# A change to a kernel

A Trainium2 kernel in raw Bass for eight cores. Each change is traced through the code before it is run; then its result is given, and at the end why.

## The inputs

From the reference program:

~~~python
D_MODEL = 1024
BATCH = 2
SEQ = 8192
DEPTH = 1
HEAD_DIM = 128
ATT_HEADS = 4
DILATED_PAIRS = ((128, 1), (512, 4), (2048, 16))
N_DIL_GROUPS = len(DILATED_PAIRS)
Q_W = N_DIL_GROUPS * ATT_HEADS * HEAD_DIM
KV_W = ATT_HEADS * HEAD_DIM
POOL_WINDOWS = (2, 4, 8, 16)
N_POOL_GROUPS = len(POOL_WINDOWS)
POOL_GROUP_DIM = 128
POOL_W = N_POOL_GROUPS * POOL_GROUP_DIM
MIX_W = KV_W + POOL_W
IN_W = Q_W + 2 * KV_W + POOL_W
BLOCK = 128
ROT_DIM = HEAD_DIM // 4
ROT_HALF = ROT_DIM // 2
ROPE_THETA = 500000.0
N_MEM = 256
X_HEADS = 4
X_W = X_HEADS * HEAD_DIM
D_FF = ((8 * D_MODEL // 3 + 255) // 256) * 256
EPS = 1e-6
NEG_INF = -1e30
kernel_name = "hybrid_pool_dilated_attn_block"
def setup_inputs(seed: int = 0) -> dict:
    key = jax.random.key(seed)
    ks = jax.random.split(key, 24)
    f32 = jnp.float32
    def w(k, shape, fan_in):
        return jax.random.normal(k, shape, f32) * (fan_in ** -0.5)
    def gain(k, shape):
        return 1.0 + 0.02 * jax.random.normal(k, shape, f32)
    x = jax.random.normal(ks[0], (BATCH, SEQ, D_MODEL), f32)
    mem = jax.random.normal(ks[1], (BATCH, N_MEM, D_MODEL), f32)
    offset = jax.random.randint(ks[2], (BATCH, 1), 0, 4096, dtype=jnp.int32)
    positions = jnp.arange(SEQ, dtype=jnp.int32)[None, :] + offset
    return {
        "x": x,
        "mem": mem,
        "positions": positions,
        "mix_norm_g": gain(ks[3], (DEPTH, D_MODEL)),
        "w_in": w(ks[4], (DEPTH, D_MODEL, IN_W), D_MODEL),
        "q_norm_g": gain(ks[5], (DEPTH, HEAD_DIM)),
        "k_norm_g": gain(ks[6], (DEPTH, HEAD_DIM)),
        "pool_w": w(ks[7], (DEPTH, N_POOL_GROUPS, POOL_GROUP_DIM, POOL_GROUP_DIM), POOL_GROUP_DIM),
        "pool_scale": gain(ks[8], (DEPTH, POOL_W)),
        "w_out": w(ks[9], (DEPTH, MIX_W, D_MODEL), MIX_W),
        "cross_norm_g": gain(ks[10], (DEPTH, D_MODEL)),
        "mem_norm_g": gain(ks[11], (DEPTH, D_MODEL)),
        "w_cq": w(ks[12], (DEPTH, D_MODEL, X_W), D_MODEL),
        "w_ckv": w(ks[13], (DEPTH, D_MODEL, 2 * X_W), D_MODEL),
        "cq_norm_g": gain(ks[14], (DEPTH, HEAD_DIM)),
        "ck_norm_g": gain(ks[15], (DEPTH, HEAD_DIM)),
        "w_co": w(ks[16], (DEPTH, X_W, D_MODEL), X_W),
        "ffn_norm_g": gain(ks[17], (DEPTH, D_MODEL)),
        "w_gate_up": w(ks[18], (DEPTH, D_MODEL, 2 * D_FF), D_MODEL),
        "w_down": w(ks[19], (DEPTH, D_FF, D_MODEL), D_FF),
    }
~~~

## The kernel

This version passes the check below. Parts that the changes do not touch are left out, as marked.

~~~python
import contextlib
import numpy as np
import concourse.bass as bass
import concourse.mybir as mybir
from concourse.bass_utils import run_bass_kernel_spmd
F32 = mybir.dt.float32
BF16 = mybir.dt.bfloat16
I32 = mybir.dt.int32
AF = mybir.ActivationFunctionType
ALU = mybir.AluOpType
N_CORES = 8
TOK = 2048
# ... lines 13 to 24 left out
NB = 5
# ... lines 26 to 58 left out
def build_program():
# ... lines 60 to 84 left out
    with es:
        arena = es.enter_context(nc.sbuf_tensor("arena", [128, ARENA_BYTES // 4], F32))
        psall = es.enter_context(nc.psum_tensor("psall", [128, 8 * 512], F32))
        psb = [psall[:, i * 512:(i + 1) * 512] for i in range(8)]
# ... lines 89 to 126 left out
        Z = 181 * KB + 256
# ... lines 128 to 166 left out
        hnh = [view(140 * KB + i * 8 * KB, 8 * 512, BF16) for i in range(2)]
        ACT_AT = [116 + 2 * f for f in range(12)] + [92 + 2 * f for f in range(8)] + [108, 110]
        actv = [view(ACT_AT[f] * KB, 1024, BF16) for f in range(22)]
        wgu = [view(Z, 4096, BF16), view(Z + 8 * KB, 4096, BF16)]
        wdn = [view(12 * KB, 22 * 256, BF16), view(164 * KB, 22 * 256, BF16)]
        sgb = [view(Z + 16 * KB + i * 2 * KB, 512, F32) for i in range(2)]
# ... lines 173 to 189 left out
        d_gu = [sem(f"d_gu{i}") for i in range(2)]
        d_dn = [sem(f"d_dn{i}") for i in range(2)]
        d_out = [sem(f"d_out{i}") for i in range(3)]
        p_gram, p_unit, p_tr, p_conv, p_pmm = (sem("p_" + n) for n in ("gram", "unit", "tr", "conv", "pmm"))
        p_s, p_pv, p_op, p_rms = (sem("p_" + n) for n in ("s", "pv", "op", "rms"))
        p_kc, p_kcs, p_vc, p_qc, p_qcs = (sem("p_" + n) for n in ("kc", "kcs", "vc", "qc", "qcs"))
        p_cs, p_cpv, p_co, p_g, p_u, p_dn = (sem("p_" + n) for n in ("cs", "cpv", "co", "g", "u", "dn"))
        a_sin, a_wsc, a_rr, a_sq, a_rq, a_v = (sem("a_" + n) for n in ("sin", "wsc", "rr", "sq", "rq", "v"))
        a_xsq, a_u, a_dst, a_pooled, a_qcopy, a_exp, a_den = (sem("a_" + n) for n in ("xsq", "u", "dst", "pooled", "qcopy", "exp", "den"))
        a_rsq, a_rsd, a_kcsq, a_kcd, a_vc = (sem("a_" + n) for n in ("rsq", "rsd", "kcsq", "kcd", "vc"))
        a_qcsq, a_qcd, a_cexp, a_crd, a_silu = (sem("a_" + n) for n in ("qcsq", "qcd", "cexp", "crd", "silu"))
        v_ones, v_eps, v_ang, v_cqs, v_gk, v_wsc = (sem("v_" + n) for n in ("ones", "eps", "ang", "cqs", "gk", "wsc"))
        v_poolw, v_ms, v_ssq, v_qs, v_tcopy = (sem("v_" + n) for n in ("poolw", "ms", "ssq", "qs", "tcopy"))
        v_mask, v_fin, v_oadd, v_norm = (sem("v_" + n) for n in ("mask", "fin", "oadd", "norm"))
        v_kc, v_qc, v_oc, v_cadd, v_act, v_out = (sem("v_" + n) for n in ("kc", "qc", "oc", "cadd", "act", "out"))
# ... lines 205 to 220 left out
        def s_place(h, r4, g):
# ... lines 222 to 240 left out
            else:
                for k in [1, 3, 5, 7, 9, 11, 13, 15, 2, 4, 6, 8, 10, 12, 14, 0, 16]:
# ... lines 243 to 246 left out
                    elif k == 0:
                        pc = 512 + 448
                    elif k == 16:
                        pc = 512 + 480
                    else:
                        pc = 512 + (k // 2 - 1) * 64
                    c0 = 1920 + 128 * k
                    out.append((pc, 4 * n, kt[:, c0:c0 + 128],
# ... lines 255 to 260 stand in the diff
            c = {"k": 0, "v": 1, "u": 2, "q0": 3, "q1": 4, "q2": 5}[kind]
            first = {"k": 0, "v": 0, "u": 15}.get(kind, 16)
            if i >= NB:
                pk, pT = UNITS[i - NB]
                if pk == "v":
                    t.wait_ge(a_v, pT + 1)
                elif pk == "u":
# ... lines 268 to 271 left out
            for kc in range(8):
# ... lines 273 to 276 left out
                mm = t.matmul(psb[i % NB], lhsT=xs(T, kc), rhs=wch[c][:, kc * 512:(kc + 1) * 512], start=kc == 0, stop=kc == 7)
            mm.then_inc(p_unit, 1)
        def pe_gram(t, T):
# ... lines 280 to 282 left out
            for kc in range(8):
                mm = t.matmul(psb[7][:, 0:128], lhsT=xs(T, kc), rhs=xs(T, kc), start=kc == 0, stop=kc == 7)
            mm.then_inc(p_gram, 1)
        def pe_trs(t, p):
# ... lines 287 to 292 left out
            for h in range(4 * len(pair_units(p))):
                mm = t.transpose(out=pb[:, h * 128:(h + 1) * 128], in_=qs[p % 3][:, h * 128:(h + 1) * 128], identity=ident)
            mm.then_inc(p_tr, 1)
        def pe_conv(t, T):
# ... lines 297 to 305 left out
            for g in range(4):
# ... lines 307 to 309 left out
                mm = t.matmul(ap2(psb[7], g * 128, [[8, 16]]), lhsT=ust[ip][:, g * 128:(g + 1) * 128], rhs=Bedge[:, g * 16:(g + 1) * 16],
                              start=False, stop=not first)
                if first:
                    mm = t.matmul(ap2(psb[7], g * 128, [[8, 16]]), lhsT=ust[i][:, g * 128:(g + 1) * 128],
                                  rhs=Bedge[:, 64 + g * 16:64 + (g + 1) * 16], start=False, stop=True)
            mm.then_inc(p_conv, 1)
        def pe_pmm(t, T):
            t.wait_ge(a_dst, T - 15)
            if T == 16:
                t.wait_ge(v_poolw, 1)
            for g in range(4):
                mm = t.matmul(psb[7][:, g * 128:(g + 1) * 128], lhsT=poolw[:, g * 128:(g + 1) * 128],
                              rhs=dst[T % 2][:, g * 128:(g + 1) * 128], start=True, stop=True)
            mm.then_inc(p_pmm, 1)
        def pe_scores(t, u):
# ... lines 325 to 332 left out
            for (pc, n, kst, qmv, _, _) in s_place(h, r4, g):
                b = sb + pc // 512
                mm = t.matmul(psb[b][:, pc % 512: pc % 512 + n], lhsT=kst, rhs=qmv, start=True, stop=True)
# ... lines 336 to 363 left out
        def pe_rms(t, j, width=512):
            if j > 0:
                t.wait_ge(a_rsd, 2 * j - 1)
            for k in range(8):
                t.wait_ge(a_rsq, 8 * j + k + 1)
                mm = t.matmul(psb[7][:, 0:width], lhsT=ones, rhs=rsq[k][:, 0:width], start=k == 0, stop=k == 7)
            mm.then_inc(p_rms, 1)
        def pe_op(t, n):
# ... lines 372 to 378 left out
            for kc in range(8):
# ... lines 380 to 382 left out
                mm = t.matmul(psb[n % 2], lhsT=wout[:, kc * 1024 + oc * 128: kc * 1024 + oc * 128 + 128], rhs=src,
                              start=kc == 0, stop=kc == 7)
            mm.then_inc(p_op, 1)
        def pe_kc(t, hh):
            if hh >= 2:
                t.wait_ge(v_kc, hh - 1)
            for kc in range(8):
# ... lines 390 to 393 left out
                mm = t.matmul(psb[2 + hh % 2][:, 0:256], lhsT=wckv[:, kc * 1024 + hh * 128: kc * 1024 + hh * 128 + 128],
# ... lines 395 to 401 left out
        def pe_vc(t, mt):
            for kc in range(8):
                mm = t.matmul(psb[5 + mt], lhsT=memn[:, kc * 256 + mt * 128: kc * 256 + mt * 128 + 128],
                              rhs=wckv[:, kc * 1024 + 512: kc * 1024 + 1024], start=kc == 0, stop=kc == 7)
            mm.then_inc(p_vc, 1)
        def pe_qc(t, i):
# ... lines 408 to 414 left out
            for kc in range(8):
# ... lines 416 to 419 left out
                mm = t.matmul(psb[2 + i % 2], lhsT=wcq[:, kc * 512 + hh * 128: kc * 512 + hh * 128 + 128],
                              rhs=hn[b % 2][:, kc * 512:(kc + 1) * 512], start=kc == 0, stop=kc == 7)
            mm.then_inc(p_qc, 1)
        def pe_qcs(t, i):
            t.wait_ge(a_qcsq, i + 1)
            t.wait_ge(a_qcd, 2 * i - 1) if i >= 1 else t.wait_ge(a_kcd, 7)
            t.matmul(psb[4], lhsT=ones, rhs=sqb[i % 2], start=True, stop=True).then_inc(p_qcs, 1)
        def pe_cs(t, k):
            b, hh, mt = k // 8, k // 2 % 4, k % 2
            if hh == 0:
                t.wait_ge(v_qc, 4 * b + 3 + mt)
            else:
                t.wait_ge(v_qc, 4 * b + hh + 1)
                t.wait_ge(a_cexp, k - 1)
            t.matmul(psb[2 + mt], lhsT=kcT[:, hh * 256 + mt * 128: hh * 256 + mt * 128 + 128],
                     rhs=qcT[b % 2][:, hh * 512:(hh + 1) * 512], start=True, stop=True).then_inc(p_cs, 1)
        def pe_cpv(t, k):
            hh, mt = k // 2 % 4, k % 2
            if k < 2:
                t.wait_ge(a_vc, 2)
            elif mt == 0:
                t.wait_ge(v_oc, k // 2)
            t.wait_ge(a_cexp, k + 1)
            t.matmul(psb[5], lhsT=vc[:, mt * 512 + hh * 128: mt * 512 + hh * 128 + 128], rhs=Pc[k % 6], start=mt == 0, stop=mt == 1)
            t.matmul(psb[6], lhsT=ones, rhs=Pc[k % 6], start=mt == 0, stop=mt == 1).then_inc(p_cpv, 1)
        def pe_co(t, n):
# ... lines 446 to 448 left out
            else:
                t.wait_ge(v_cadd, n - 1)
            if n == 0:
                t.wait_ge(d_wco, 16)
            for kc in range(4):
                if oc == 0:
                    t.wait_ge(v_oc, 4 * b + kc + 1)
# ... lines 456 to 461 stand in the diff
                pe_gram(t, T)
                pe_unit(t, "k", T)
                if T > 3:
                    pe_unit(t, "v", T)
                if T >= 2:
                    pe_trs(t, T - 2)
                if T == 3:
                    for tv in range(4):
                        pe_unit(t, "v", tv)
            for T in range(16, 32):
                if T < 18:
                    pe_gram(t, T)
                pe_unit(t, "v", T)
                pe_unit(t, "q0", T)
                pe_trs(t, 14 if T == 16 else pair_no("q0", T - 1))
                if 16 <= T - 1 < 28:
                    pe_conv(t, T - 1)
                pe_unit(t, "q1", T)
                if 16 <= T - 1 < 28:
                    pe_pmm(t, T - 1)
                pe_unit(t, "q2", T)
                pe_trs(t, 15 if T == 16 else pair_no("k", T - 1))
                pe_unit(t, "k", T)
                if T < 31:
                    for tu in u_list(T):
                        pe_unit(t, "u", tu)
            pe_unit(t, "u", 28)
            pe_unit(t, "u", 29)
# ... lines 490 to 688 stand in the diff
                    for ol in range(2):
                        for t2 in range(2):
                            if on >= 2:
                                t.wait_ge(v_out, on - 1)
                            if idx == 0 and ol == 0:
                                t.wait_ge(v_act, 44 * half + 42 + t2 + 1)
                            for f in range(22):
                                mm = t.matmul(psb[4 + on % 2], lhsT=wdn[wi][:, f * 256 + ol * 128: f * 256 + ol * 128 + 128],
                                              rhs=actv[f][:, t2 * 512:(t2 + 1) * 512], start=f == 0, stop=f == 21)
                            mm.then_inc(p_dn, 1)
                            on += 1
                            if half == 0 and idx in (1, 2) and (ol, t2) == (0, 1):
                                pe_rms(t, 6 + idx)
# ... lines 702 to 740 left out
        def act_u(a, T):
            a.wait_ge(p_unit, UN["u", T] + 1)
            if T - 2 >= 16:
                a.wait_ge(p_conv, T - 17)
            a.activation(out=ust[T % 3], in_=psb[UN["u", T] % NB], func=AF.Copy, scale=st(RR, T % 4)).then_inc(a_u, 1)
# ... lines 746 to 762 left out
        def act_qcopy(a, p):
# ... lines 764 to 771 left out
        def act_dst(a, T):
            a.wait_ge(p_conv, T - 15)
            if T >= 18:
                a.wait_ge(p_pmm, T - 17)
            a.activation(out=dst[T % 2], in_=psb[7], func=AF.Copy).then_inc(a_dst, 1)
        def act_pooled(a, T):
            a.wait_ge(p_pmm, T - 15)
            if T == 16:
                a.wait_ge(v_poolw, 1)
                a.wait_ge(a_sin, 3)
            a.activation(out=ap2(pooled, (T - 16) * 8, [[2048, 4], [128, 16], [1, 8]]),
                         in_=ap2(psb[7], 0, [[128, 4], [8, 16], [1, 8]]), func=AF.Copy).then_inc(a_pooled, 1)
        def act_exp(a, u):
            sb = 2 * (u % 2)
            a.wait_ge(p_s, u + 1)
            if u >= 4:
                a.wait_ge(p_pv, u - 3)
            a.activation(out=Pt[u % 4], in_=psall[:, sb * 512:(sb + 2) * 512], func=AF.Exp).then_inc(a_exp, 1)
# ... lines 790 to 800 left out
        def act_rsd(a, j, width=512):
            a.wait_ge(p_rms, j + 1)
            if j >= 1:
                a.wait_ge(v_norm, 8 * j)
            a.activation(out=rsd[:, 0:width], in_=psb[7][:, 0:width], func=AF.Ln, bias=col(C_EPS), scale=1.0 / D).then_inc(a_rsd, 1)
            a.wait_ge(a_rsd, 2 * j + 1)
            a.activation(out=rsd[:, 0:width], in_=rsd[:, 0:width], func=AF.Exp, scale=-0.5).then_inc(a_rsd, 1)
# ... lines 808 to 812 left out
        def act_hsq(a, j, tb, hf):
            if j < 5:
                a.wait_ge(v_oadd, 8 * tb + 4 * hf + 4)
            else:
                a.wait_ge(v_cadd, 8 * tb + 4 * hf + 4)
            for k in range(4 * hf, 4 * hf + 4):
                act_rsq(a, j, k, hv(k, tb))
# ... lines 820 to 824 left out
        def act_kcd(a, hh):
            a.wait_ge(p_kcs, hh + 1)
            if hh >= 2:
                a.wait_ge(v_kc, hh - 1)
            a.activation(out=sdk[hh % 2], in_=psb[4][:, 0:256], func=AF.Ln, bias=col(C_EPS), scale=1.0 / 128).then_inc(a_kcd, 1)
            a.wait_ge(a_kcd, 2 * hh + 1)
            a.activation(out=sdk[hh % 2], in_=sdk[hh % 2], func=AF.Exp, scale=-0.5).then_inc(a_kcd, 1)
        def act_vc(a, mt):
            a.wait_ge(p_vc, mt + 1)
            a.activation(out=vc[:, mt * 512:(mt + 1) * 512], in_=psb[5 + mt], func=AF.Copy).then_inc(a_vc, 1)
        def act_qcsq(a, i):
            a.wait_ge(p_qc, i + 1)
            if i >= 2:
                a.wait_ge(p_qcs, i - 1)
            a.activation(out=sqb[i % 2], in_=psb[2 + i % 2], func=AF.Square).then_inc(a_qcsq, 1)
        def act_qcd(a, i):
            a.wait_ge(p_qcs, i + 1)
            if i >= 2:
                a.wait_ge(v_qc, i - 1)
            sd = sdr[i % 2]
            a.activation(out=sd, in_=psb[4], func=AF.Ln, bias=col(C_EPS), scale=1.0 / 128).then_inc(a_qcd, 1)
            a.wait_ge(a_qcd, 2 * i + 1)
            a.activation(out=sd, in_=sd, func=AF.Exp, scale=-0.5).then_inc(a_qcd, 1)
        def act_cexp(a, k):
            a.wait_ge(p_cs, k + 1)
            if k >= 6:
                a.wait_ge(p_cpv, k - 5)
            a.activation(out=Pc[k % 6], in_=psb[2 + k % 2], func=AF.Exp).then_inc(a_cexp, 1)
        def act_crd(a, u):
            a.wait_ge(p_cpv, 2 * u + 2)
            if u >= 2:
                a.wait_ge(v_oc, u - 1)
            rd = rdn[u % 2]
# ... lines 858 to 863 stand in the diff
            a.dma_start(out=view(1 * KB, 256, F32), in_=gain_d).then_inc(d_gain, 16)
            ss3 = [[32, 32], [1, 16]]
            a3 = ap2(ang, 0, [[16, 32], [1, 16]])
            a.wait_ge(v_ang, 11)
# ... lines 868 to 891 left out
            for T in range(16, 32):
# ... lines 893 to 914 left out
                if T >= 17:
                    act_qcopy(a, pair_no("k", T - 1))
# ... lines 917 to 919 left out
                act_sq(a, "k", T)
                act_rq(a, pair_no("k", T))
            act_u(a, 28)
            act_u(a, 29)
# ... lines 924 to 942 stand in the diff
            act_msq(a, 1)
            act_hsq(a, 1, 0, 0)
# ... lines 945 to 1060 stand in the diff
                    act_rsd(a, 6 + idx)
        def dve_wsc(v, n):
            v.wait_ge((d_w if n < 4 else d_wa)[n % 4], 16 * max(n // 4, 1))
            for k in (0, 2):
                o, i, g = w_out_in(n, k)
                ins = v.tensor_scalar(out=o, in0=i, scalar1=g, scalar2=None, op0=ALU.mult)
            ins.then_inc(v_wsc, 1)
        def dve_gram(v, T):
# ... lines 1069 to 1079 left out
            v.tensor_scalar(out=st(EP, i), in0=st(S0, i), scalar1=128 * EPSV, scalar2=128 * EPSV * EPSV,
                            op0=ALU.mult, op1=ALU.add).then_inc(v_ms, 1)
        def dve_eps(v, T):
# ... lines 1083 to 1085 left out
            v.tensor_scalar(out=st(EP, T % 4), in0=st(S0, T % 4), scalar1=128 * EPSV / D, scalar2=128 * EPSV * EPSV,
                            op0=ALU.mult, op1=ALU.add).then_inc(v_ms, 1)
# ... lines 1088 to 1138 left out
        def dve_fin(v, c):
            h, r4 = c // 4, c % 4
            v.wait_ge(a_den, 2 * c + 2)
            v.tensor_tensor(out=attnT[:, h * 2048 + r4 * 512:h * 2048 + (r4 + 1) * 512], in0=psb[4 + c % 2], in1=rdt[c % 2],
                            op=ALU.mult).then_inc(v_fin, 1)
        def dve_norm(v, j, hf, dst_k, src_k, g0, width=512):
            for k in range(4 * hf, 4 * hf + 4):
                if k == 0:
                    v.wait_ge(a_rsd, 2 * j + 2)
                v.scalar_tensor_tensor(out=dst_k(k), in0=src_k(k), scalar=col(g0 + k), in1=rsd[:, 0:width],
                                       op0=ALU.mult, op1=ALU.mult).then_inc(v_norm, 1)
        def dve_norm_mem(v, hf):
            dve_norm(v, 0, hf, lambda k: memn[:, k * 256:(k + 1) * 256], lambda k: memf[:, k * 256:(k + 1) * 256], C_MEM, 256)
        def dve_norm_mix(v, b, hf):
            if b >= 2:
                v.wait_ge(p_qc, 4 * b - 4)
            dve_norm(v, b + 1, hf, lambda k: hn[b % 2][:, k * 512:(k + 1) * 512], lambda k: hv(k, b), C_CROSS)
        def dve_norm_ffn(v, b, hf):
            dve_norm(v, b + 5, hf, lambda k: hnh[b % 2][:, k * 512:(k + 1) * 512], lambda k: hv(k, b), C_FFN)
        def dve_oadd(v, n):
            tb, oc = n // 8, n % 8
            if oc == 0:
                v.wait_ge(d_h[tb], 16)
            v.wait_ge(p_op, n + 1)
            v.tensor_tensor(out=hv(oc, tb), in0=psb[n % 2], in1=hv(oc, tb), op=ALU.add).then_inc(v_oadd, 1)
        def dve_kc(v, hh):
            v.wait_ge(a_kcd, 2 * hh + 2)
            v.scalar_tensor_tensor(out=kcT[:, hh * 256:(hh + 1) * 256], in0=psb[2 + hh % 2][:, 0:256], scalar=col(C_CK),
                                   in1=sdk[hh % 2], op0=ALU.mult, op1=ALU.mult).then_inc(v_kc, 1)
        def dve_qc(v, i):
            b, hh = i // 4, i % 4
            v.wait_ge(a_qcd, 2 * i + 2)
            if b >= 2:
                v.wait_ge(p_cs, 8 * b - 8)
            v.scalar_tensor_tensor(out=qcT[b % 2][:, hh * 512:(hh + 1) * 512], in0=psb[2 + i % 2], scalar=col(C_CQS),
                                   in1=sdr[i % 2], op0=ALU.mult, op1=ALU.mult).then_inc(v_qc, 1)
        def dve_oc(v, u):
            b, hh = u // 4, u % 4
            v.wait_ge(a_crd, 2 * u + 2)
            v.tensor_tensor(out=ocT[b][:, hh * 512:(hh + 1) * 512], in0=psb[5], in1=rdn[u % 2], op=ALU.mult).then_inc(v_oc, 1)
        def dve_cadd(v, n):
# ... lines 1180 to 1185 stand in the diff
            v.memset(col(C_EPS), EPSV).then_inc(v_eps, 1)
            C1 = 6.28125
            C2 = float(2 * np.pi - 6.28125)
# ... lines 1189 to 1192 left out
            v.tensor_tensor(out=ap2(ang, 0, [[16, 32], [1, 16]]), in0=ap2(posf, 0, [[1, 32], [0, 16]]),
                            in1=ap2(invf, 0, [[0, 32], [1, 16]]), op=ALU.mult).then_inc(v_ang, 1)
            v.wait_ge(v_ang, 2)
            v.tensor_scalar(out=kf, in0=ang, scalar1=float(1.0 / (2 * np.pi)), scalar2=None, op0=ALU.mult).then_inc(v_ang, 1)
# ... lines 1197 to 1201 left out
            v.scalar_tensor_tensor(out=ang, in0=kf, scalar=-C1, in1=ang, op0=ALU.mult, op1=ALU.add).then_inc(v_ang, 1)
            v.wait_ge(v_ang, 6)
            v.scalar_tensor_tensor(out=ang, in0=kf, scalar=-C2, in1=ang, op0=ALU.mult, op1=ALU.add).then_inc(v_ang, 1)
            v.wait_ge(v_ang, 7)
            v.tensor_scalar(out=kf, in0=ang, scalar1=PI, scalar2=-2 * PI, op0=ALU.is_gt, op1=ALU.mult).then_inc(v_ang, 1)
# ... lines 1207 to 1209 left out
            v.tensor_scalar(out=kf, in0=ang, scalar1=-PI, scalar2=2 * PI, op0=ALU.is_lt, op1=ALU.mult).then_inc(v_ang, 1)
# ... lines 1211 to 1215 left out
            v.tensor_scalar(out=kf, in0=ang2, scalar1=PI, scalar2=-2 * PI, op0=ALU.is_gt, op1=ALU.mult).then_inc(v_ang, 1)
# ... lines 1217 to 1220 left out
            v.tensor_scalar(out=col(C_CQS), in0=col(C_CQ), scalar1=SC, scalar2=None, op0=ALU.mult).then_inc(v_cqs, 1)
            v.wait_ge(d_gain, 16)
            v.tensor_scalar(out=gk, in0=gk, scalar1=float(128.0 ** 0.5), scalar2=None, op0=ALU.mult).then_inc(v_gk, 1)
            for T in range(16):
# ... lines 1225 to 1236 left out
                if T == 15:
                    v.wait_ge(d_psc, 16)
                    v.wait_ge(d_pwf, 16)
                    v.tensor_tensor(out=poolw, in0=pwf, in1=psc, op=ALU.mult).then_inc(v_poolw, 1)
# ... lines 1241 to 1268 left out
            for n in range(0, 8):
                dve_oadd(v, n)
            dve_norm_mem(v, 0)
            dve_oadd(v, 8)
            dve_norm_mem(v, 1)
            dve_oadd(v, 9)
            dve_oadd(v, 10)
# ... lines 1276 to 1375 stand in the diff
                            v.wait_ge(p_dn, on + 1)
                            if on >= 3:
                                v.wait_ge(d_out[on % 3], 16 * (on // 3))
                            v.tensor_tensor(out=ost[on % 3], in0=psb[4 + on % 2], in1=hv(idx * 2 + ol, half * 2 + t2),
                                            op=ALU.add).then_inc(v_out, 1)
                            on += 1
                    if half == 0 and idx in (1, 2):
                        dve_norm_ffn(v, 1 + idx, 0)
                        dve_norm_ffn(v, 1 + idx, 1)
# ... lines 1385 to 1399 left out
        def pool_rope(g, p):
# ... lines 1401 to 1409 left out
            g.tensor_tensor(out=ap2(rt1[i], 0, t3), in0=src, in1=ap2(cosT, T * 16, [[0, nh], [0, 2], [1, 16]]),
                            op=ALU.mult).then_inc(g_rope, 1)
# ... lines 1412 to 1415 left out
        def pool_program(g):
# ... lines 1417 to 1448 left out
            pool_rope(g, 47)
            g.wait_ge(p_unit, UN["q2", 31] + 1)
            wload(g, view(142 * KB, 3072, BF16), mask_d[:, 2304:5376], d_mk1r)
            for i in range(4):
                g.wait_ge(d_vst[i], 128)
            g.wait_ge(p_pv, 2)
            for i in range(2):
                wload(g, wout[:, i * 4096:(i + 1) * 4096], w_out_d[:, i * 4096:(i + 1) * 4096], d_wout[i])
            g.wait_ge(p_s, N_AU)
            for i in range(2):
                wload(g, wckv[:, i * 4096:(i + 1) * 4096], w_ckv_d[:, i * 4096:(i + 1) * 4096], d_wckv[i])
            wload(g, wcq, w_cq_d, d_wcq)
            wload(g, wco, w_co_d, d_wco)
            for kind, half, idx in FT:
                if kind == "gu":
                    m = 11 * half + idx
                    if m == 0:
                        g.wait_ge(p_op, 32)
                    elif m > 1:
                        g.wait_ge(p_u, 4 * (m - 1))
                    wload(g, wgu[m % 2], w_gu_d[idx], d_gu[m % 2])
# ... lines 1470 to 1495 left out
        def sp_program(s):
# ... lines 1497 to 1523 left out
            on = 0
# ... lines 1525 to 1533 left out
        with nc.Block() as block:
            @block.tensor
            def _(t):
                pe_program(t)
            @block.scalar
            def _(a):
                act_program(a)
            @block.vector
            def _(v):
                dve_program(v)
            @block.gpsimd
            def _(g):
                pool_program(g)
            @block.sync
            def _(s):
# ... lines 1549 to 1552 left out
    kc = K // 128
# ... lines 1554 to 1585 left out
    mm = np.arange(4)[:, None]
# ... lines 1587 to 1607 left out
def kernel(x, mem, positions, mix_norm_g, w_in, q_norm_g, k_norm_g, pool_w, pool_scale, w_out,
# ... lines 1609 to 1613 left out
    B, S, _ = x.shape
# ... lines 1615 to 1622 left out
    wgu = np.asarray(w_gate_up, f32)[0]
# ... lines 1624 to 1678 left out
~~~

## The check

Each version is built for the chip and then run in the instruction-level simulator with its race detector on. The run must end, and the outputs must be finite and agree with the reference within bounds. A version can fail by a data race, a semaphore race, a deadlock, NaN or inf, wrong values, a read of memory that it has not written, or a refusal by the build. The simulator fills memory that was never written with NaN and refuses most reads of bytes that still belong to an earlier tile.

## Change 1, to the kernel above

~~~diff
--- before.py
+++ after.py
@@ -255,6 +255,11 @@
                                 ap2(QT[h][0], r4 * 128 + i0, [[512, 4], [1, n]]),
                                 v1[vi][:, k * 128:(k + 1) * 128], (i0, [[128, 4], [1, n]])))
             return out
+        def gu_of(n):
+            half, idx = n // 44, n % 44 // 4
+            fl, t2 = (n % 2, n // 2) if n < 4 else (n // 2 % 2, n % 2)
+            gb, ub = (7, 4) if n < 4 else ((2 * n + 2) % 4, (2 * n + 3) % 4)
+            return half, idx, fl, t2, gb, ub
         FT = [(kind, half, i) for half in range(2) for kind, cnt in (("gu", 11), ("dn", 4)) for i in range(cnt)]
         def pe_unit(t, kind, T):
             i = UN[kind, T]
@@ -456,6 +461,37 @@
                 mm = t.matmul(psb[n % 2], lhsT=wco[:, kc * 1024 + oc * 128: kc * 1024 + oc * 128 + 128],
                               rhs=ocT[b][:, kc * 512:(kc + 1) * 512], start=kc == 0, stop=kc == 3)
             mm.then_inc(p_co, 1)
+        def pe_gate(t, n):
+            half, idx, fl, t2, gb, _ = gu_of(n)
+            w = 11 * half + idx
+            t.wait_ge(d_gu[w % 2], 16 * (w // 2 + 1))
+            if n == 0:
+                t.wait_ge(a_rsd, 14)
+            elif n < 4:
+                t.wait_ge(a_silu, n)
+            elif n == 4:
+                t.wait_ge(a_cexp, 32)
+            elif n == 5:
+                t.wait_ge(v_cadd, 32)
+            else:
+                t.wait_ge(v_act, n - 1)
+            for kc in range(8):
+                if idx == 0:
+                    t.wait_ge(v_norm, 8 * (5 + 2 * half + t2) + kc + 1)
+                mm = t.matmul(psb[gb], lhsT=wgu[w % 2][:, kc * 512 + fl * 128: kc * 512 + fl * 128 + 128],
+                              rhs=hnh[t2][:, kc * 512:(kc + 1) * 512], start=kc == 0, stop=kc == 7)
+            mm.then_inc(p_g, 1)
+        def pe_up(t, n):
+            half, idx, fl, t2, _, ub = gu_of(n)
+            w = 11 * half + idx
+            if n == 0:
+                t.wait_ge(a_qcd, 32)
+            elif n < 4:
+                t.wait_ge(v_act, n)
+            for kc in range(8):
+                mm = t.matmul(psb[ub], lhsT=wgu[w % 2][:, kc * 512 + 256 + fl * 128: kc * 512 + 256 + fl * 128 + 128],
+                              rhs=hnh[t2][:, kc * 512:(kc + 1) * 512], start=kc == 0, stop=kc == 7)
+            mm.then_inc(p_u, 1)
         def pe_program(t):
             t.wait_ge(v_ones, 1)
             for T in range(16):
@@ -490,199 +526,208 @@
             pe_trs(t, 46)
             pe_conv(t, 28)
             pe_unit(t, "u", 30)
+            pe_unit(t, "u", 31)
             pe_pmm(t, 28)
+            pe_trs(t, 47)
             pe_conv(t, 29)
-            pe_unit(t, "u", 31)
+            pe_scores(t, 0)
             pe_pmm(t, 29)
-            pe_conv(t, 30)
-            pe_trs(t, 47)
-            pe_pmm(t, 30)
-            pe_conv(t, 31)
-            pe_scores(t, 0)
-            pe_pmm(t, 31)
             pe_scores(t, 1)
             for u in range(2, N_AU + LAG):
+                if u == 2:
+                    pe_conv(t, 30)
                 if u < N_AU:
                     pe_scores(t, u)
+                if u == 3:
+                    pe_pmm(t, 30)
+                if u == 5:
+                    pe_pmm(t, 31)
                 pe_values(t, u - LAG)
+                if u == 3:
+                    pe_conv(t, 31)
             for n in range(0, 7):
                 pe_op(t, n)
             pe_rms(t, 0, 256)
             for n in range(7, 11):
                 pe_op(t, n)
             pe_rms(t, 1)
-            for n in range(11, 15):
-                pe_op(t, n)
+            pe_op(t, 11)
             pe_kc(t, 0)
             pe_kc(t, 1)
             pe_kcs(t, 0)
             pe_vc(t, 0)
             pe_kcs(t, 1)
+            pe_op(t, 12)
+            pe_vc(t, 1)
             pe_kc(t, 2)
-            pe_vc(t, 1)
             pe_kc(t, 3)
             pe_kcs(t, 2)
-            pe_op(t, 15)
+            pe_op(t, 13)
             pe_kcs(t, 3)
-            pe_op(t, 16)
+            pe_op(t, 14)
             pe_qc(t, 0)
             pe_qc(t, 1)
+            pe_op(t, 15)
             pe_qcs(t, 0)
+            pe_op(t, 16)
+            pe_qcs(t, 1)
             pe_op(t, 17)
+            pe_qc(t, 2)
             pe_rms(t, 2)
-            pe_qcs(t, 1)
-            pe_qc(t, 2)
+            pe_qc(t, 3)
+            pe_qcs(t, 2)
             pe_op(t, 18)
-            pe_qcs(t, 2)
             pe_op(t, 19)
-            pe_qc(t, 3)
-            pe_op(t, 20)
             pe_qcs(t, 3)
             pe_cs(t, 0)
-            for n in range(21, 24):
-                pe_op(t, n)
+            pe_op(t, 20)
+            pe_cpv(t, 0)
             pe_cs(t, 1)
             pe_cs(t, 2)
-            pe_cpv(t, 0)
-            pe_op(t, 24)
+            pe_op(t, 21)
             pe_cs(t, 3)
             pe_cs(t, 4)
+            pe_op(t, 22)
+            pe_cs(t, 5)
             pe_cpv(t, 1)
-            pe_op(t, 25)
-            pe_cs(t, 5)
             pe_cs(t, 6)
-            pe_rms(t, 3)
+            pe_op(t, 23)
             pe_cs(t, 7)
+            pe_op(t, 24)
             pe_qc(t, 4)
-            pe_cpv(t, 2)
             pe_qc(t, 5)
             pe_qcs(t, 4)
+            pe_cpv(t, 2)
             pe_cpv(t, 3)
-            pe_op(t, 26)
+            pe_op(t, 25)
             pe_qcs(t, 5)
-            pe_op(t, 27)
             pe_qc(t, 6)
+            pe_rms(t, 3)
             pe_qc(t, 7)
             pe_cpv(t, 4)
+            pe_qcs(t, 6)
+            pe_op(t, 26)
             pe_cpv(t, 5)
-            pe_qcs(t, 6)
+            pe_qcs(t, 7)
+            pe_op(t, 27)
+            pe_cs(t, 8)
             pe_op(t, 28)
-            pe_op(t, 29)
-            pe_qcs(t, 7)
             pe_cpv(t, 6)
-            pe_cs(t, 8)
             pe_cpv(t, 7)
-            pe_op(t, 30)
             pe_cs(t, 9)
             pe_cs(t, 10)
+            pe_op(t, 29)
+            pe_cs(t, 11)
+            pe_cpv(t, 8)
+            pe_cs(t, 12)
+            pe_op(t, 30)
+            pe_cpv(t, 9)
             pe_op(t, 31)
-            pe_cs(t, 11)
-            pe_cs(t, 12)
-            pe_cpv(t, 8)
-            pe_cpv(t, 9)
             pe_cs(t, 13)
+            pe_cs(t, 14)
+            pe_cpv(t, 10)
+            pe_cs(t, 15)
+            pe_cpv(t, 11)
+            pe_qc(t, 8)
             pe_co(t, 0)
-            pe_cs(t, 14)
+            pe_qc(t, 9)
+            pe_qcs(t, 8)
+            pe_rms(t, 4)
+            pe_cpv(t, 12)
+            pe_qcs(t, 9)
+            pe_cpv(t, 13)
+            pe_qc(t, 10)
             pe_co(t, 1)
             pe_co(t, 2)
-            pe_cs(t, 15)
-            pe_rms(t, 4)
-            pe_qc(t, 8)
-            pe_qc(t, 9)
-            pe_qcs(t, 8)
-            pe_cpv(t, 10)
-            pe_cpv(t, 11)
+            pe_qcs(t, 10)
+            pe_qc(t, 11)
             pe_co(t, 3)
-            pe_co(t, 4)
-            pe_qcs(t, 9)
-            pe_qc(t, 10)
-            pe_cpv(t, 12)
-            pe_qc(t, 11)
-            pe_cpv(t, 13)
-            pe_qcs(t, 10)
-            for n in range(5, 8):
-                pe_co(t, n)
             pe_qcs(t, 11)
             pe_cpv(t, 14)
+            pe_cs(t, 16)
             pe_cpv(t, 15)
-            for n in range(16, 20):
-                pe_cs(t, n)
+            pe_co(t, 4)
+            pe_cs(t, 17)
+            pe_cs(t, 18)
+            pe_co(t, 5)
+            pe_cs(t, 19)
+            pe_cs(t, 20)
+            pe_co(t, 6)
             pe_cpv(t, 16)
-            pe_cs(t, 20)
+            pe_co(t, 7)
             pe_cpv(t, 17)
+            pe_cs(t, 21)
             pe_co(t, 8)
+            pe_cs(t, 22)
             pe_co(t, 9)
-            pe_rms(t, 5)
-            pe_cs(t, 21)
-            pe_cs(t, 22)
+            pe_cs(t, 23)
             pe_co(t, 10)
+            pe_qc(t, 12)
             pe_cpv(t, 18)
-            pe_cpv(t, 19)
-            pe_cs(t, 23)
-            pe_co(t, 11)
-            pe_qc(t, 12)
             pe_qc(t, 13)
             pe_qcs(t, 12)
+            pe_cpv(t, 19)
+            pe_co(t, 11)
+            pe_co(t, 12)
+            pe_qcs(t, 13)
+            pe_rms(t, 5)
+            pe_qc(t, 14)
             pe_cpv(t, 20)
+            pe_co(t, 13)
             pe_cpv(t, 21)
-            for n in range(12, 15):
-                pe_co(t, n)
-            pe_qcs(t, 13)
-            pe_qc(t, 14)
+            pe_qc(t, 15)
+            pe_co(t, 14)
+            pe_qcs(t, 14)
+            pe_co(t, 15)
+            pe_qcs(t, 15)
             pe_cpv(t, 22)
             pe_cpv(t, 23)
-            pe_qc(t, 15)
-            pe_qcs(t, 14)
-            for n in range(15, 18):
-                pe_co(t, n)
-            pe_qcs(t, 15)
             pe_cs(t, 24)
-            pe_co(t, 18)
-            pe_co(t, 19)
+            pe_cs(t, 25)
             pe_rms(t, 6)
-            pe_cs(t, 25)
+            pe_cs(t, 26)
             pe_cpv(t, 24)
-            pe_cs(t, 26)
-            pe_co(t, 20)
-            pe_co(t, 21)
             pe_cpv(t, 25)
             pe_cs(t, 27)
+            pe_co(t, 16)
+            pe_gate(t, 0)
             pe_cs(t, 28)
-            pe_co(t, 22)
+            pe_co(t, 17)
+            pe_up(t, 0)
             pe_cpv(t, 26)
             pe_cpv(t, 27)
             pe_cs(t, 29)
+            pe_co(t, 18)
+            pe_gate(t, 1)
+            pe_cpv(t, 28)
+            pe_cpv(t, 29)
+            pe_co(t, 19)
             pe_cs(t, 30)
+            pe_co(t, 20)
+            pe_up(t, 1)
+            pe_cs(t, 31)
+            pe_cpv(t, 30)
+            pe_co(t, 21)
+            pe_cpv(t, 31)
+            pe_gate(t, 2)
+            pe_co(t, 22)
             pe_co(t, 23)
-            pe_cs(t, 31)
+            pe_up(t, 2)
+            pe_co(t, 24)
+            pe_co(t, 25)
+            pe_gate(t, 3)
+            pe_co(t, 26)
+            pe_co(t, 27)
+            pe_up(t, 3)
             for n in range(28, 32):
-                pe_cpv(t, n)
-            for n in range(24, 32):
                 pe_co(t, n)
-            n = on = 0
+            on = 0
             for kind, half, idx in FT:
                 if kind == "gu":
-                    wi = (11 * half + idx) % 2
-                    t.wait_ge(d_gu[wi], 16 * ((11 * half + idx) // 2 + 1))
-                    for fl in range(2):
-                        for t2 in range(2):
-                            gb, ub = (2 * n) % 4, (2 * n + 1) % 4
-                            if n < 2:
-                                t.wait_ge(v_cadd, 32)
-                                t.wait_ge(a_cexp, 32)
-                            else:
-                                t.wait_ge(v_act, n - 1)
-                            for kc in range(8):
-                                if idx == 0 and fl == 0:
-                                    t.wait_ge(v_norm, 8 * (5 + 2 * half + t2) + kc + 1)
-                                mm = t.matmul(psb[gb], lhsT=wgu[wi][:, kc * 512 + fl * 128: kc * 512 + fl * 128 + 128],
-                                              rhs=hnh[t2][:, kc * 512:(kc + 1) * 512], start=kc == 0, stop=kc == 7)
-                            mm.then_inc(p_g, 1)
-                            for kc in range(8):
-                                mm = t.matmul(psb[ub], lhsT=wgu[wi][:, kc * 512 + 256 + fl * 128: kc * 512 + 256 + fl * 128 + 128],
-                                              rhs=hnh[t2][:, kc * 512:(kc + 1) * 512], start=kc == 0, stop=kc == 7)
-                            mm.then_inc(p_u, 1)
-                            n += 1
+                    for n in range(44 * half + 4 * idx, 44 * half + 4 * idx + 4):
+                        if n >= 4:
+                            pe_gate(t, n)
+                            pe_up(t, n)
                 else:
                     wi = (4 * half + idx) % 2
                     t.wait_ge(d_dn[wi], 16 * ((4 * half + idx) // 2 + 1))
@@ -858,6 +903,11 @@
             a.activation(out=rd, in_=psb[6], func=AF.Ln).then_inc(a_crd, 1)
             a.wait_ge(a_crd, 2 * u + 1)
             a.activation(out=rd, in_=rd, func=AF.Exp, scale=-1.0).then_inc(a_crd, 1)
+        def act_silu(a, n):
+            a.wait_ge(p_g, n + 1)
+            if n >= 2:
+                a.wait_ge(v_act, n - 1)
+            a.activation(out=sgb[n % 2], in_=psb[gu_of(n)[4]], func=AF.Silu).then_inc(a_silu, 1)
         def act_program(a):
             a.dma_start(out=posi, in_=pos_d).then_inc(d_pos, 16)
             a.dma_start(out=invf, in_=invf_d).then_inc(d_invf, 16)
@@ -924,19 +974,23 @@
             act_qcopy(a, 46)
             act_dst(a, 28)
             act_u(a, 30)
+            act_u(a, 31)
             act_pooled(a, 28)
+            act_qcopy(a, 47)
             act_dst(a, 29)
-            act_u(a, 31)
+            act_exp(a, 0)
             act_pooled(a, 29)
-            act_dst(a, 30)
-            act_qcopy(a, 47)
-            act_pooled(a, 30)
-            act_dst(a, 31)
-            act_exp(a, 0)
-            act_pooled(a, 31)
             for u in range(1, N_AU + DLAG):
                 if u < N_AU:
                     act_exp(a, u)
+                if u == 1:
+                    act_dst(a, 30)
+                if u == 2:
+                    act_pooled(a, 30)
+                if u == 3:
+                    act_dst(a, 31)
+                if u == 4:
+                    act_pooled(a, 31)
                 if u >= DLAG and (u - DLAG) % 3 == 2:
                     act_den(a, (u - DLAG) // 3)
             act_msq(a, 0)
@@ -945,116 +999,118 @@
             act_rsd(a, 0, 256)
             act_hsq(a, 1, 0, 1)
             act_rsd(a, 1)
-            act_hsq(a, 2, 1, 0)
             act_kcsq(a, 0)
             act_kcsq(a, 1)
             act_kcd(a, 0)
+            act_hsq(a, 2, 1, 0)
+            act_kcd(a, 1)
             act_vc(a, 0)
-            act_kcd(a, 1)
+            act_vc(a, 1)
             act_kcsq(a, 2)
-            act_vc(a, 1)
             act_kcsq(a, 3)
             act_kcd(a, 2)
             act_kcd(a, 3)
-            act_hsq(a, 2, 1, 1)
             act_qcsq(a, 0)
             act_qcsq(a, 1)
             act_qcd(a, 0)
-            act_rsd(a, 2)
+            act_hsq(a, 2, 1, 1)
             act_qcd(a, 1)
             act_qcsq(a, 2)
+            act_rsd(a, 2)
+            act_qcsq(a, 3)
             act_qcd(a, 2)
-            act_qcsq(a, 3)
-            act_hsq(a, 3, 2, 0)
             act_qcd(a, 3)
             for n in range(0, 3):
                 act_cexp(a, n)
+            act_hsq(a, 3, 2, 0)
+            for n in range(3, 6):
+                act_cexp(a, n)
+            act_crd(a, 0)
+            act_cexp(a, 6)
+            act_cexp(a, 7)
             act_hsq(a, 3, 2, 1)
-            act_cexp(a, 3)
-            act_cexp(a, 4)
-            act_crd(a, 0)
-            act_cexp(a, 5)
-            act_cexp(a, 6)
-            act_rsd(a, 3)
-            act_cexp(a, 7)
             act_qcsq(a, 4)
             act_qcsq(a, 5)
             act_qcd(a, 4)
             act_crd(a, 1)
             act_qcd(a, 5)
-            act_hsq(a, 4, 3, 0)
             act_qcsq(a, 6)
+            act_rsd(a, 3)
             act_qcsq(a, 7)
+            act_qcd(a, 6)
             act_crd(a, 2)
-            act_qcd(a, 6)
             act_qcd(a, 7)
             act_cexp(a, 8)
             act_crd(a, 3)
-            for n in range(9, 13):
-                act_cexp(a, n)
-            act_hsq(a, 4, 3, 1)
+            act_cexp(a, 9)
+            act_cexp(a, 10)
+            act_hsq(a, 4, 3, 0)
+            act_cexp(a, 11)
+            act_cexp(a, 12)
+            act_crd(a, 4)
             act_cexp(a, 13)
             act_cexp(a, 14)
-            act_crd(a, 4)
+            act_hsq(a, 4, 3, 1)
             act_cexp(a, 15)
-            act_rsd(a, 4)
             act_qcsq(a, 8)
+            act_crd(a, 5)
             act_qcsq(a, 9)
             act_qcd(a, 8)
-            act_crd(a, 5)
+            act_rsd(a, 4)
             act_qcd(a, 9)
-            act_hsq(a, 5, 0, 0)
+            act_crd(a, 6)
             act_qcsq(a, 10)
+            act_qcd(a, 10)
             act_qcsq(a, 11)
-            act_crd(a, 6)
-            act_qcd(a, 10)
             act_qcd(a, 11)
             act_cexp(a, 16)
             act_crd(a, 7)
             act_cexp(a, 17)
             act_cexp(a, 18)
-            act_hsq(a, 5, 0, 1)
+            act_hsq(a, 5, 0, 0)
             act_cexp(a, 19)
             act_cexp(a, 20)
             act_crd(a, 8)
-            act_rsd(a, 5)
             act_cexp(a, 21)
             act_cexp(a, 22)
-            act_crd(a, 9)
+            act_hsq(a, 5, 0, 1)
             act_cexp(a, 23)
             act_qcsq(a, 12)
+            act_qcsq(a, 13)
+            act_qcd(a, 12)
+            act_crd(a, 9)
+            act_qcd(a, 13)
+            act_rsd(a, 5)
             act_hsq(a, 6, 1, 0)
-            act_qcd(a, 12)
-            act_qcsq(a, 13)
+            act_qcsq(a, 14)
             act_crd(a, 10)
-            act_qcd(a, 13)
-            act_qcsq(a, 14)
-            act_crd(a, 11)
             act_qcsq(a, 15)
             act_qcd(a, 14)
+            act_qcd(a, 15)
             act_hsq(a, 6, 1, 1)
-            act_qcd(a, 15)
+            act_crd(a, 11)
             act_cexp(a, 24)
+            act_cexp(a, 25)
             act_rsd(a, 6)
-            act_cexp(a, 25)
+            act_crd(a, 12)
             act_cexp(a, 26)
-            act_crd(a, 12)
             act_cexp(a, 27)
+            act_silu(a, 0)
             act_cexp(a, 28)
             act_crd(a, 13)
-            for n in range(29, 32):
-                act_cexp(a, n)
+            act_cexp(a, 29)
+            act_silu(a, 1)
             act_crd(a, 14)
+            act_cexp(a, 30)
+            act_cexp(a, 31)
             act_crd(a, 15)
-            n = 0
+            act_silu(a, 2)
+            act_silu(a, 3)
             for kind, half, idx in FT:
                 if kind == "gu":
-                    for _ in range(4):
-                        a.wait_ge(p_g, n + 1)
-                        if n >= 2:
-                            a.wait_ge(v_act, n - 1)
-                        a.activation(out=sgb[n % 2], in_=psb[(2 * n) % 4], func=AF.Silu).then_inc(a_silu, 1)
-                        n += 1
+                    for n in range(44 * half + 4 * idx, 44 * half + 4 * idx + 4):
+                        if n >= 4:
+                            act_silu(a, n)
                 elif half == 0 and idx in (1, 2):
                     act_hsq(a, 6 + idx, 1 + idx, 0)
                     act_hsq(a, 6 + idx, 1 + idx, 1)
@@ -1180,6 +1236,12 @@
             b, oc = n // 8, n % 8
             v.wait_ge(p_co, n + 1)
             v.tensor_tensor(out=hv(oc, b), in0=psb[n % 2], in1=hv(oc, b), op=ALU.add).then_inc(v_cadd, 1)
+        def dve_act(v, n):
+            _, idx, fl, t2, _, ub = gu_of(n)
+            v.wait_ge(p_u, n + 1)
+            v.wait_ge(a_silu, n + 1)
+            v.tensor_tensor(out=actv[idx * 2 + fl][:, t2 * 512:(t2 + 1) * 512], in0=sgb[n % 2], in1=psb[ub],
+                            op=ALU.mult).then_inc(v_act, 1)
         def dve_program(v):
             v.memset(ones, 1.0).then_inc(v_ones, 1)
             v.wait_ge(d_cols, 16)
@@ -1276,100 +1338,105 @@
             dve_norm_mix(v, 0, 0)
             dve_oadd(v, 11)
             dve_norm_mix(v, 0, 1)
-            for n in range(12, 15):
-                dve_oadd(v, n)
-            for n in range(0, 3):
-                dve_kc(v, n)
+            dve_kc(v, 0)
+            dve_oadd(v, 12)
+            dve_kc(v, 1)
+            dve_kc(v, 2)
+            dve_oadd(v, 13)
+            dve_kc(v, 3)
+            dve_oadd(v, 14)
             dve_oadd(v, 15)
-            dve_kc(v, 3)
+            dve_qc(v, 0)
             dve_oadd(v, 16)
-            dve_qc(v, 0)
             dve_oadd(v, 17)
+            dve_qc(v, 1)
             dve_norm_mix(v, 1, 0)
-            dve_qc(v, 1)
+            dve_qc(v, 2)
             dve_oadd(v, 18)
             dve_norm_mix(v, 1, 1)
-            dve_qc(v, 2)
-            for n in range(19, 22):
-                dve_oadd(v, n)
             dve_qc(v, 3)
-            for n in range(22, 26):
+            for n in range(19, 23):
                 dve_oadd(v, n)
             dve_oc(v, 0)
-            dve_norm_mix(v, 2, 0)
-            dve_norm_mix(v, 2, 1)
+            dve_oadd(v, 23)
+            dve_oadd(v, 24)
             dve_qc(v, 4)
-            dve_oadd(v, 26)
+            dve_oadd(v, 25)
             dve_oc(v, 1)
             dve_qc(v, 5)
+            dve_norm_mix(v, 2, 0)
+            dve_qc(v, 6)
+            dve_oadd(v, 26)
+            dve_norm_mix(v, 2, 1)
+            dve_oc(v, 2)
+            dve_qc(v, 7)
             dve_oadd(v, 27)
-            dve_oc(v, 2)
             dve_oadd(v, 28)
-            dve_qc(v, 6)
+            dve_oc(v, 3)
             dve_oadd(v, 29)
-            dve_qc(v, 7)
             dve_oadd(v, 30)
-            dve_oc(v, 3)
+            dve_oc(v, 4)
             dve_oadd(v, 31)
-            for n in range(0, 3):
+            dve_cadd(v, 0)
+            dve_oc(v, 5)
+            dve_qc(v, 8)
+            dve_norm_mix(v, 3, 0)
+            dve_qc(v, 9)
+            dve_cadd(v, 1)
+            dve_oc(v, 6)
+            dve_cadd(v, 2)
+            dve_qc(v, 10)
+            dve_norm_mix(v, 3, 1)
+            dve_qc(v, 11)
+            dve_cadd(v, 3)
+            dve_cadd(v, 4)
+            dve_oc(v, 7)
+            for n in range(5, 9):
                 dve_cadd(v, n)
-            dve_oc(v, 4)
-            dve_norm_mix(v, 3, 0)
-            dve_norm_mix(v, 3, 1)
-            dve_qc(v, 8)
-            dve_oc(v, 5)
-            dve_cadd(v, 3)
-            dve_qc(v, 9)
-            dve_cadd(v, 4)
-            dve_cadd(v, 5)
-            dve_oc(v, 6)
-            dve_cadd(v, 6)
-            dve_qc(v, 10)
-            dve_cadd(v, 7)
-            dve_qc(v, 11)
-            dve_oc(v, 7)
-            dve_cadd(v, 8)
-            dve_cadd(v, 9)
             dve_oc(v, 8)
-            dve_cadd(v, 10)
+            for n in range(9, 12):
+                dve_cadd(v, n)
+            dve_qc(v, 12)
+            dve_cadd(v, 12)
+            dve_oc(v, 9)
+            dve_qc(v, 13)
             dve_norm_ffn(v, 0, 0)
-            dve_oc(v, 9)
-            dve_cadd(v, 11)
+            dve_cadd(v, 13)
             dve_norm_ffn(v, 0, 1)
-            dve_cadd(v, 12)
-            dve_qc(v, 12)
-            dve_cadd(v, 13)
-            dve_cadd(v, 14)
             dve_oc(v, 10)
-            dve_qc(v, 13)
-            dve_oc(v, 11)
             dve_cadd(v, 15)
             dve_qc(v, 14)
-            for n in range(16, 20):
+            dve_cadd(v, 14)
+            dve_qc(v, 15)
+            dve_oc(v, 11)
+            dve_norm_ffn(v, 1, 0)
+            dve_oc(v, 12)
+            dve_cadd(v, 16)
+            dve_cadd(v, 17)
+            dve_norm_ffn(v, 1, 1)
+            dve_act(v, 0)
+            dve_oc(v, 13)
+            dve_cadd(v, 18)
+            dve_cadd(v, 19)
+            dve_oc(v, 14)
+            dve_cadd(v, 20)
+            dve_act(v, 1)
+            dve_cadd(v, 21)
+            dve_oc(v, 15)
+            dve_cadd(v, 22)
+            dve_cadd(v, 23)
+            dve_act(v, 2)
+            for n in range(24, 28):
                 dve_cadd(v, n)
-            dve_qc(v, 15)
-            dve_norm_ffn(v, 1, 0)
-            dve_cadd(v, 20)
-            dve_oc(v, 12)
-            dve_cadd(v, 21)
-            dve_cadd(v, 22)
-            dve_norm_ffn(v, 1, 1)
-            dve_oc(v, 13)
-            dve_cadd(v, 23)
-            dve_oc(v, 14)
-            dve_oc(v, 15)
-            for n in range(24, 32):
+            dve_act(v, 3)
+            for n in range(28, 32):
                 dve_cadd(v, n)
-            n = on = 0
+            on = 0
             for kind, half, idx in FT:
                 if kind == "gu":
-                    for fl in range(2):
-                        for t2 in range(2):
-                            v.wait_ge(p_u, n + 1)
-                            v.wait_ge(a_silu, n + 1)
-                            v.tensor_tensor(out=actv[idx * 2 + fl][:, t2 * 512:(t2 + 1) * 512], in0=sgb[n % 2], in1=psb[(2 * n + 1) % 4],
-                                            op=ALU.mult).then_inc(v_act, 1)
-                            n += 1
+                    for n in range(44 * half + 4 * idx, 44 * half + 4 * idx + 4):
+                        if n >= 4:
+                            dve_act(v, n)
                 else:
                     for ol in range(2):
                         for t2 in range(2):
~~~

### Trace

1. Hunks in order.
- `gu_of(n)`: half, idx, fl, t2 and banks; gate/up in 7/4 for n < 4, else `(2*n+2)%4` and `(2*n+3)%4`.
- `pe_gate`, `pe_up`: banks 7, 4, then 0–3; waits on d_gu, a_rsd, a_silu, a_cexp, v_cadd, v_act, a_qcd, v_norm.
- `pe_program`: unit u31 and `pe_trs(47)` move ahead of conv 29; conv/pmm 30 and 31 move into the score loop; op, kc, qc, cs, cpv, co and rms are reordered; gates 0–3 go among the last co.
- `act_silu`: sgb, bank from `gu_of`.
- `act_program`: `act_u(31)` moves before `act_pooled(28)`; dst/pooled 30 and 31 move into the exp loop; the rest is reordered.
- `dve_act` and the DVE order: actv, early acts 0–3, `dve_cadd(v, 15)` before `dve_cadd(v, 14)`.

2. Gate/up banks. n = 0 gives (7, 4), n = 4 gives 10%4 = 2 and 3, n = 5 gives 0 and 1, n = 43 gives 0 and 1, n = 44 gives 2 and 3. Gate 0 waits `a_rsd` 14, the second increment of rsd 6, so bank 7's rms 6 has been read. Gate 1 waits `a_silu` 1. `pe_up` 0 waits `a_qcd` 32, the end of the last reader of bank 4; up 1 waits `v_act` 1. Gate 4 waits `a_cexp` 32 for banks 2 and 3; gate 5 waits `v_cadd` 32 for banks 0 and 1; gate 6 waits `v_act` 5, which is act 4 done. These close.

3. Weights and norms for the gates. n = 0..3 all have idx 0, so w = 0, `d_gu[0]` at 16. t2 = 0 needs v_norm 41..48 (`dve_norm_ffn` 0), t2 = 1 needs 49..56. Pool refills wgu[0] for m = 2 at `p_u` 4, after the four ups. Nothing is wrong here. What else occupies actv[0], actv[1] (116–120 KB) or sgb while cross attention still runs stands in lines left out, so that stays open.

4. DVE order of cadd 15 and 14. Does the count mislead? co 14 waits v_cadd 13 and co 15 waits 14, both met by cadd 0..13, so cadd 15 can run first. co 16 overwrites bank 0 and waits v_cadd 15, a value that cadd 15 alone would reach while cadd 14 is pending. PE, however, passes `pe_cs(t, 25)` before co 16, with `t.wait_ge(v_qc, 4 * b + 3 + mt)` = 16; qc 15 sits behind cadd 14 on the Vector queue, which the Trainium skill (PSUM page) calls strict FIFO, with the next op not starting until the pipe empties (VectorE page). `act_hsq(6,1,1)` waits 16, both adds. Odd, but ordered.

5. Cross-attention order, sampled. First trips: cexp 0–2 need cs 0–2, which need v_qc 3, 4, 2; hsq(3,2,0) needs oadd 19, whose op 19 precedes cs 0. Middle: cpv 12 waits v_oc 6, oc 5 follows cadd 0, and co 0 is issued before cpv 12 on PE. Last: cpv 31 waits a_cexp 32; cexp 31 needs cs 31, issued earlier, and p_cpv 26. crd 14 follows silu 1, whose gate 1 precedes cpv 28. No cycle appears in these.

6. The pooling tail. Bank 7 holds in turn conv T, then pmm T, then conv T+1. Counts: conv 16 makes p_conv 1 (`a.wait_ge(p_conv, T - 15)` in `act_dst`), so conv T makes p_conv T − 15. `act_u` has:
`if T - 2 >= 16: a.wait_ge(p_conv, T - 17)`.
For T = 30 that is 13, conv 28. For T = 31 it is 14, conv 29. It is needed: `ust[T % 3]` is ust[1] for both 31 and 28, and conv 29 reads ust 29 and the previous tile's ust 28.

7. New ACT order: `act_dst(28)`, `act_u(30)`, `act_u(31)`, `act_pooled(28)`, `act_qcopy(47)`, `act_dst(29)`. So ACT stops in `act_u(31)` until conv 29 completes, and pooled 28 cannot be issued before that. ACT is strict FIFO (PSUM page), so nothing passes the wait.

8. New PE order: conv 28, unit u30, unit u31, pmm 28, trs 47, conv 29. pmm 28 writes `psb[7][:, g * 128:(g + 1) * 128]` after a_dst 13, which dst 28 supplies before the ACT stop. conv 29 then writes `ap2(psb[7], g * 128, [[8, 16]])` in the same bank, which pooled 28 still has to read: `in_=ap2(psb[7], 0, ...)` behind `a.wait_ge(p_pmm, T - 15)`.

9. Does conv 29 wait for pooled 28? The head of `pe_conv` (lines 297 to 305) is left out. The question can be tested on the old order: PE ran pmm 28 then conv 29 with nothing between, and ACT ran dst 28, act_u 30, pooled 28, dst 29. Conv 29's input is ust 29, made by act_u 29, which comes before act_qcopy 46 and dst 28. So no data wait of conv 29 could have implied pooled 28; pmm 28's own waits are a_dst only. For the old version to be free of a race on bank 7, conv T has to wait on the pooled count of T − 1, 13 here, directly.

10. Following that: conv 29 waits pooled 28; pooled 28 is queued behind act_u 31; act_u 31 waits conv 29. p_conv stands at 13 and the pooled count at 12. No other instruction raises either: pooled 28 is the thirteenth, conv 29 the fourteenth. trs 47 also lies before conv 29 on PE; if its hidden waits need qcopy 47, which is also behind act_u 31, the same cycle closes earlier. Were the pooled wait absent, conv 29 would overwrite bank 7 before pooled 28 read it, and ACT would still read it afterwards: a fault either way.

11. Remaining places, briefly. conv/pmm 30 and 31 inside the score loop share bank 7 with whatever `pe_values` uses; its banks are in lines left out, and pooled 31 now follows exp 4 while values 3 may need only exp 3. That is only a possible hazard and lies after the stop.

12. Weighing. The cycle of steps 7 to 10 involves fixed queue orders and printed counts, with one hidden wait forced by the passing order. It holds on every schedule and comes before the score loop, so it is met before any open question. The forecast is that ACT stands at `act_u(31)`, PE at or before conv 29, and the run never ends.

Verdict before the run: it deadlocks (chance of passing: 4 in 100).

### Result

The version deadlocked.

~~~text
DeadlockException: Deadlock detected!
simulate(): machine quiescent with 5 timeline(s) still parked — deadlock:
  Core 0: ACT waits for PE, PE waits for ACT.
  Core 0: ACT is stuck at I-8060 (EventSemaphore, just before kernel.py:790): p_conv (Sem165) is 13 and must be >= 14. PE I-2174 (Matmult, kernel.py:315) would add 1, but comes 8 instructions after I-2166, where PE is stuck; 2 more instructions would add to it.
  Core 0: PE is stuck at I-2166 (EventSemaphore, just before kernel.py:313): a_pooled (Sem191) is 12 and must be >= 13. ACT I-8063 (Activation, kernel.py:827) would add 1, but comes 3 instructions after I-8060, where ACT is stuck; 3 more instructions would add to it.
  Core 0: SP is stuck at I-11190 (EventSemaphore, just before kernel.py:1557): p_pv (Sem168) is 0 and must be >= 12. PE I-2236 (Matmult, kernel.py:367) would add 1, but comes 70 instructions after I-2166, where PE is stuck; 47 more instructions would add to it.
  Core 0: PL is stuck at I-11012 (EventSemaphore, just before kernel.py:1466): p_pv (Sem168) is 0 and must be >= 2. PE I-2236 (Matmult, kernel.py:367) would add 1, but comes 70 instructions after I-2166, where PE is stuck; 47 more instructions would add to it.
  Core 0: DVE is stuck at I-9948 (EventSemaphore, just before kernel.py:1171): a_qcopy (Sem192) is 31 and must be >= 32. ACT I-8065 (Activation, kernel.py:815) would add 1, but comes 5 instructions after I-8060, where ACT is stuck.
~~~

## Trying a fix

Steps 7 to 10 found this. ACT I-8060 is the p_conv 14 wait of act_u(a, 31). PE I-2166 is conv 29's a_pooled 13 wait, fed by the queued act_pooled(a, 28). Moving act_u(a, 31) below act_pooled(a, 28) and act_qcopy(a, 47) breaks the cycle.

~~~diff
--- before.py
+++ after.py
@@ -975,7 +975,7 @@
             act_dst(a, 28)
             act_u(a, 30)
-            act_u(a, 31)
             act_pooled(a, 28)
             act_qcopy(a, 47)
+            act_u(a, 31)
             act_dst(a, 29)
             act_exp(a, 0)
~~~

Pooled 28 now raises a_pooled to 13 without conv 29, so conv 29 can supply p_conv 14 to both act_u(a, 31) and dst 29. Nothing else printed needs a_u for tile 31 before that. Hidden until now are the bank 7 hand-over from pooled 31 to the values, the reuse of bank 3 by scores 1 and the swapped cadd 14 and 15. Their guards partly stand in left-out lines, but the queue orders look consistent. Chance of passing: 77 in 100.

The patched version failed with a data race.

~~~text
RaceCondition: Single-core race (core 0)
WRITE(arena) without proper synchronization with prior op READ(arena) which is PE instruction #1737, but this WRITE is only synchronized with PE instructions through #1736. The current op is SDMA packets on SWDGE queue 0 (qPoolDynamic) engines 0,1,2,3,4,5,6,7,8,9,10,11,12,13,14,15 (#23 on engine 0).
Prior Instruction I-2264 :  PE Matmult out=[dt.float32@psall_set+3584:[[4096, 128], [1, 128]]] in=[dt.bfloat16@arena_set+1024:[[105984, 128], [1, 128]], dt.bfloat16@arena_set+100480:[[105984, 128], [1, 128]]] start_tensor_calc=True stop_tensor_calc=False tile_size=(128, 128) tile_position=(0, 0) 
[cut]
~~~

### A second try, on top of the first

The first fault is gone: both sides now pass tile 29, and a race that the deadlock hid shows. The message is cut, but PE I-2264 writes psall+3584, bank 7, with start True and stop False, reading arena+1024: conv 31's first matmul. The SWDGE write is ordered only through #1736. Pool's `g.wait_ge(p_pv, 2)` fits: values 1 ends there, and the change put `pe_conv(t, 31)` right after it at u == 3. The wout load released by that wait thus likely overwrites an operand that conv 31 still reads. The old order had the whole tail before the scores. pmm 31, at u == 5, comes after p_pv 3 and is likewise uncovered. The load needs the tail's end: pmm 31 is the sixteenth p_pmm, behind conv 31 on PE. Moving conv 31 ahead of values 1 would leave pmm 31 exposed.

~~~diff
--- before.py
+++ after.py
@@ -1520,4 +1520,5 @@
                 g.wait_ge(d_vst[i], 128)
             g.wait_ge(p_pv, 2)
+            g.wait_ge(p_pmm, 16)
             for i in range(2):
                 wload(g, wout[:, i * 4096:(i + 1) * 4096], w_out_d[:, i * 4096:(i + 1) * 4096], d_wout[i])
~~~

The count 16 comes from pmm 31, which PE issues after conv 31, so both wout loads follow every pooling read. PE reaches pmm 31 through scores 5 and dst 31, and neither should need a later Pool load, so no cycle is expected. Open are other loads that the old tail order guarded, the hand-over of bank 7 from pooled 31 to the values, and the swapped adds; these rest partly on left-out lines. Chance of passing: 77 in 100.

The patched version passed the check.

The pass shows that the two edits together end the hang and the race; the patched version was not run on a chip. It cures both. It gives up the overlap of the `wout` loads with the steps from values 1 to pmm 31. The reported race needs only conv 31, sixteenth on `p_conv`; that pmm 31 needs cover too was a guess at left-out addresses. "The old order had the whole tail before the scores" is false: `pe_scores(t, 0)` stood before `pe_pmm(t, 31)`.

## Why change 1 failed

Two rules decide the case.

An in-order queue cannot issue an increment that stands behind its own wait. This comes from the code and the first message, and the Trainium skill (PSUM page) calls ScalarE's queue strict FIFO, so a chip would hang too (not run). Before the change `act_u(a, 31)` stood behind `act_pooled(a, 28)` and `act_dst(a, 29)`, and dst 29 already waits for conv 29.

A wait for a count covers what PE issued up to that increment and nothing later. `g.wait_ge(p_pv, 2)` never named the pooling. It covered the pooling reads because PE issued conv 31 and pmm 31 before any `pe_values`. The change moved both behind increments that satisfy this wait and left the wait as it was. The bytes shared with `wout` stand in left-out lines; the report and the pass fit that reading.

The trace in hindsight. Steps 6 to 10 decided the first fault. Step 9 inferred a wait in left-out lines; the message confirms it.

Step 10 is false in "No other instruction raises either": the message counts 2 more for `p_conv` and 3 more for `a_pooled`, all queued later. Its aside on trs 47 is settled: PE passed it and stopped in conv 29.

Step 4 is false in "the next op not starting until the pipe empties": the VectorE page says a next op that is not held starts earlier and denies a visibility fence. The firmer order is rms 6, ahead of co 16 on PE, needing hsq(6,1,1), which waits `v_cadd` 16.

The second fault was missed. Step 11 looked at the moved conv and pmm 30 and 31 for bank 7 only, and did not ask which waits on other queues had relied on their old place.

The failing version does not reach step 3's actv/sgb doubt or step 11's bank 7 doubt. The patched version keeps change 1's order at both places and showed no fault there with the race detector on.

To carry over. When an instruction that waits on another engine is moved earlier in an in-order queue, list the increments it now precedes and check whether the awaited instruction, or any instruction ahead of it in its own queue, needs one of them, directly or through another engine. When one is moved later, list the increments that now precede it and check which waits on other queues counted on it being done.
